# A change to a kernel

A Trainium2 kernel in raw Bass. Each change is traced through the code before it is run; then its result is given, and at the end why.

## The inputs

From the reference program:

~~~python
D_MODEL = 1024
BATCH = 1
SEQ = 512
DEPTH = 2
GRID_W = 64
CTX_LEN = 256
N_EVEN = (DEPTH + 1) // 2
N_ODD = DEPTH // 2
EPS = 1e-6
ROPE_BASE = 10000.0
RET_HEADS = 4
RET_DK = 128
RET_DV = 128
RET_CHUNK = 128
RET_QK = RET_HEADS * RET_DK
RET_VW = RET_HEADS * RET_DV
LRU_WIDTH = 512
LRU_BLOCKS = 8
LRU_BLOCK = LRU_WIDTH // LRU_BLOCKS
LRU_CONV = 4
LRU_C = 8.0
AB_SPLITS = (RET_QK, 2 * RET_QK, 2 * RET_QK + RET_VW, 2 * RET_QK + 2 * RET_VW,
             2 * RET_QK + 2 * RET_VW + LRU_WIDTH)
AB_IN = 2 * RET_QK + 2 * RET_VW + 2 * LRU_WIDTH
AB_MIX = RET_VW + LRU_WIDTH
MLA_HEADS = 16
MLA_NOPE = 64
MLA_ROPE = 32
MLA_V = 64
MLA_Q_RANK = 384
MLA_KV_RANK = 256
MLA_IN = MLA_Q_RANK + MLA_KV_RANK + MLA_ROPE
MLA_Q_BLOCK = 128
MLA_SCALE = (MLA_NOPE + MLA_ROPE) ** -0.5
MOE_GROUPS = 4
MOE_PER_GROUP = 8
MOE_EXPERTS = MOE_GROUPS * MOE_PER_GROUP
MOE_TOPK = 2
MOE_HIDDEN = 512
MOE_BLOCK = 128
kernel_name = 'hybrid_retention_rglru_mla_hmoe_dit'
~~~

The reference program's inputs, by name, type and shape:

~~~text
x: float32 [1, 512, 1024]
c: float32 [1, 1024]
ctx: float32 [1, 256, 1024]
c_ctx: float32 [1024]
ada_w: float32 [2, 1024, 6144]
ada_b: float32 [2, 6144]
norm_g: float32 [2, 2, 1024]
ab_w_in: float32 [1, 1024, 3072]
ab_w_out: float32 [1, 1024, 1024]
ret_decay_logit: float32 [1, 2, 4]
lru_conv_w: float32 [1, 4, 512]
lru_conv_b: float32 [1, 512]
lru_gate_w: float32 [1, 2, 2, 8, 64, 64]
lru_gate_b: float32 [1, 2, 2, 512]
lru_lambda: float32 [1, 2, 512]
mla_w_in: float32 [1, 1024, 672]
mla_q_norm_g: float32 [1, 384]
mla_kv_norm_g: float32 [1, 256]
mla_w_uq: float32 [1, 384, 1536]
mla_w_ukv: float32 [1, 256, 2048]
mla_w_out: float32 [1, 1024, 1024]
moe_group_w: float32 [2, 1024, 4]
moe_group_b: float32 [2, 4]
moe_expert_w: float32 [2, 1024, 32]
moe_expert_b: float32 [2, 32]
moe_w_gate: float32 [2, 32, 1024, 512]
moe_w_up: float32 [2, 32, 1024, 512]
moe_w_down: float32 [2, 32, 512, 1024]
final_norm_g: float32 [1024]
~~~

## The kernel

This version passes the check below. Parts that the changes do not touch are left out, as marked.

~~~python
import math
from contextlib import ExitStack
import numpy as np
import concourse.bass as bass
from concourse import mybir
F32 = mybir.dt.float32
I32 = mybir.dt.int32
ALU = mybir.AluOpType
ACT = mybir.ActivationFunctionType
AX = mybir.AxisListType.X
P = 128
DM = 1024
SEQ = 512
CTX = 256
TOK = CTX + SEQ
DEPTH = 2
KD = DM // P
CT = CTX // P
NT = TOK // P
# ... lines 20 to 22 left out
RH, RD = 4, 128
LW = 512
LT = LW // P
# ... lines 26 to 29 left out
AH, NOPE, ROPE, VD = 16, 64, 32, 64
# ... lines 31 to 33 left out
E = G * EPG
HID = 512
# ... lines 36 to 42 stand in the diff
    def __call__(self, ins):
        self.n += 1
        ins.then_inc(self.sem, 1)
        self.eng.wait_ge(self.sem, self.n)
class Scope:
    def __init__(self, nc, tag):
        self.nc, self.tag, self.stack, self.sems = nc, tag, ExitStack(), []
# ... lines 50 to 57 left out
    def sb(self, name, shape, dt=F32):
        return self.stack.enter_context(self.nc.sbuf_tensor(f"{self.tag}_{name}", shape, dt))
    def ps(self, name, shape, dt=F32):
        return self.stack.enter_context(self.nc.psum_tensor(f"{self.tag}_{name}", shape, dt))
    def sem(self, name):
        self.sems.append(self.nc.alloc_semaphore(f"{self.tag}_{name}"))
        return self.sems[-1]
# ... lines 65 to 67 left out
    V = nc.vector
# ... lines 69 to 88 left out
def carve(space):
    used = [0]
    def piece(_name, shape):
        size = math.prod(shape[1:])
        part = space[:, used[0]:used[0] + size]
        used[0] += size
        if len(shape) == 3:
            return part.rearrange("p (a b) -> p a b", a=shape[1])
        if len(shape) == 4:
            return part.rearrange("p (a b c) -> p a b c", a=shape[1], b=shape[2])
        return part
    return piece
class RowNorm:
    def __init__(self, nc, c, a, s, t0, x_ready, sb):
        self.nc, self.c, self.a, self.t0, self.x_ready, self.T = nc, c, a, t0, x_ready, NT - t0
        T = self.T
        self.g = sb("ng", [P, DM])
        self.junk = sb("njunk", [P, DM])
        self.ms, self.root, self.rstd, self.tmp = (s.sb(n, [P, T]) for n in ("nms", "nroot", "nrstd", "ntmp"))
        self.eps = s.sb("neps", [P, 1])
        self.g_ready, self.eps_set, self.sq_done, self.root_done = (
            s.sem(n) for n in ("norm_g_ready", "norm_eps_set", "norm_sq_done", "norm_root_done"))
# ... lines 111 to 125 left out
    def __init__(self, nc, c, a, s, layer, sub, t0, x_ready, h_out=None, sb=None, hT_free=None,
                 pairs=1, logits=None):
        sb = sb or s.sb
        super().__init__(nc, c, a, s, t0, x_ready, sb)
        self.layer, self.sub, self.h_out, self.hT_free = layer, sub, h_out, hT_free
        self.HB = 2
        self.streams = range(1 if t0 else 2)
        self.mb = sb("nmb", [P, len(self.streams), 2, DM])
        self.h = sb("nh", [P, self.HB, DM])
        self.pairs = pairs
        self.tp = [s.ps(f"ntp{i}", [P, 4, P]) for i in range(2 * pairs)]
        if logits is not None:
            self.lps = logits
            self.rw = sb("nrw", [P, KD, ROUTES])
            self.rb = sb("nrb", [P, ROUTES])
            self.rw_ready, self.lg_done, self.lg_out = (s.sem(n) for n in ("rw_ready", "lg_done", "lg_out"))
        self.m_ready, self.m_done, self.scaled, self.h_done, self.tr_done, self.ev_act, self.ev_dve = (
            s.sem(n) for n in ("norm_m_ready", "norm_m_done", "norm_scaled", "norm_h_done", "norm_tr_done", "norm_ev_act", "norm_ev_dve"))
        self.h_stored = [s.sem(f"norm_h_stored{i}") for i in range(self.HB)]
# ... lines 145 to 151 left out
        for st in self.streams:
# ... lines 153 to 156 left out
        a, layer = self.a, self.layer
# ... lines 158 to 185 left out
        V = self.nc.vector
# ... lines 187 to 190 left out
        for st in self.streams:
# ... lines 192 to 196 left out
        st = 1 if self.t0 + t < CT else 0
# ... lines 198 to 204 left out
    def shift(self, pool, t):
        st = 1 if self.t0 + t < CT else 0
        pool.wait_ge(self.scaled, t + 1)
        h = self.h[:, t % self.HB, :]
        self.nc.gpsimd.tensor_add(h, h, self.mb[:, st, 0, :]).then_inc(self.h_done, 1)
# ... lines 210 to 213 left out
        for half in range(2):
# ... lines 215 to 226 left out
    def second_half(self, eng, t, copy=None):
# ... lines 228 to 244 left out
        rows = a["ctx"][0, t * P:(t + 1) * P, :] if t < CT else a["x"][0, (t - CT) * P:(t - CT + 1) * P, :]
        eng.dma_start(c.X[:, t, :], rows).then_inc(ready[t], 16)
def ab_project(nc, c, a, k, hT, rows, u, yT, space):
    with Scope(nc, "abp") as s:
        S = 2
# ... lines 250 to 253 left out
        NC = NW + LT
        NB = NC + 4 * LT
# ... lines 256 to 265 left out
        R, I = ([RI[:, (2 * n + i) * TOK:(2 * n + i + 1) * TOK] for i in range(2)] for n in range(2))
        xc = s.sb("xc", [P, U_LEN])
# ... lines 268 to 274 stand in the diff
        t2 = gt[:, 0:L2 * RH * RD // 2].rearrange("p (t h n) -> p t h n", t=L2, h=RH)
        AC = 2048
        ROUNDS = DEPTH * 6 * DM // AC
# ... lines 278 to 290 left out
        scale, shift = s.sb("scale", [P, 2, KD]), s.sb("shift", [P, 2, KD])
# ... lines 292 to 299 left out
        gps = [(gates_ctx[:, g, :], gates_lat[g][:]) for g in range(2)]
# ... lines 301 to 325 left out
        ADA_AT = [2 + 7 * r + r // 4 + at for r in range(ROUNDS - 1) for at in (0, 1, 1, 2, 2, 3, 3, 4)]
# ... lines 327 to 342 left out
        def _(sp):
# ... lines 344 to 347 left out
            def ada_chunk(r, kk, buf, ready):
                l, cols = ada_columns(r)
                sp.dma_start(buf, a["ada_w"][l, :, cols].rearrange("(p k) n -> p k n", k=KD)[:, kk, :]).then_inc(ready, 16)
# ... lines 351 to 360 stand in the diff
            block_of(0)
# ... lines 362 to 368 left out
            for dg in range(4):
                for half in range(2):
                    src = a["lru_gate_w"][0, dg // 2, dg % 2].rearrange("(c b) i j -> b i c j", b=2)
# ... lines 372 to 377 stand in the diff
                    if n + S < len(BLOCKS_IN_ORDER):
                        sp.wait_ge(w_free, n + 1)
                        block_of(n + S)
                for n in range(len(ADA_AT)):
                    if ADA_AT[n] == i:
# ... lines 383 to 389 stand in the diff
                            sp.wait_ge(mod_done, r)
                            for st in range(2):
                                sp.dma_start(c.mods[st, l, cols].rearrange("(j n) -> j n", n=512),
                                             bias_rows(bias, st)).then_inc(stored, 16)
# ... lines 394 to 402 stand in the diff
            nc.gpsimd.memset(sT[:], 0.0).then_inc(zeroed, 1)
# ... lines 404 to 421 left out
            for n, (b, lo) in enumerate((b, lo) for b in range(2) for lo in (0, L2)):
                pool.wait_ge(ev_act, C + (b + 1) * NT)
                xr = rows[:, b, CT + lo:CT + lo + L2, :].rearrange("p t (h two n) -> p t h two n", h=RH, two=2)
                x1, x2 = xr[:, :, :, 0, :], xr[:, :, :, 1, :]
# ... lines 426 to 659 left out
    def __init__(self, sync, early, gpsimd, vector, scalar, done):
        self.sync, self.early, self.gpsimd, self.vector, self.scalar, self.done = sync, early, gpsimd, vector, scalar, done
def small_tables(nc, a, k, s, lam, take, dm):
    NZ = 2 * RH + 2 * LT
    z, az, e, q, x2, acc = (take(n, [P, NZ]) for n in ("z", "az", "e", "q", "x2", "acc"))
# ... lines 665 to 667 left out
    ready, io, e_in, e_out, chain, lg_ready, xi_done, dm_done, dcols = (
        s.sem(n) for n in ("ready", "io", "e_in", "e_out", "tchain", "lg_ready", "xi_done", "dm_done", "dcols"))
# ... lines 670 to 690 left out
        link = Chain(dve, chain)
        V = nc.vector
# ... lines 693 to 710 left out
        link(V.scalar_tensor_tensor(out=k.sp[:], in0=acc[:], scalar=2.0, in1=z[:], op0=ALU.mult, op1=ALU.add))
# ... lines 712 to 735 left out
        st = s.sb("st", [P, 2, NT, RH, RD])
# ... lines 737 to 856 left out
        sg = rows[:, 3]
# ... lines 858 to 861 left out
        chain, root_done, r_done, tr, tr_ev, mm, x_done = (
            s.sem(n) for n in ("chain", "root_done", "r_done", "tr", "tr_ev", "mm", "x_done"))
        logits = tp[0][:].rearrange("p h n -> p (h n)")[:, 0:NT * ROUTES].rearrange("p (t n) -> p t n", t=NT)
        norm = NormModulate(nc, c, a, s, 0, 1, 0, lambda eng, t: eng.wait_ge(x_done, 2 * t + 2), c.h_rows,
                            logits=logits)
# ... lines 867 to 943 left out
    st = 1 if t0 + t < CT else 0
    for half in range(2):
# ... lines 946 to 951 left out
    for st in range(streams):
        sp.dma_start(gate[:, st], c.mods[st, layer:layer + 1, (sub * 3 + 2) * DM:(sub * 3 + 3) * DM]
                     .to_broadcast([P, DM])).then_inc(ready, 16)
def ab_layer(nc, c, a, k):
    with Scope(nc, "ab") as s:
        rows = s.sb("rows", [P, 4, NT, QK])
        yT = s.sb("yT", [P, LT, TOK])
        space = s.sb("w", [P, KD * DM])
# ... lines 960 to 963 left out
        gate = s.sb("gate", [P, 2, DM])
# ... lines 965 to 970 left out
def mla_latents(nc, c, a, hT, k):
    IN = QR + KVR + ROPE
    L = NT - CT
    with Scope(nc, "mlat") as s:
        w = k.w_in
        take = carve(k.QT[:].rearrange("p h n -> p (h n)"))
# ... lines 977 to 981 left out
# ... lines 982 to 988 stand in the diff
            s.sem(n) for n in ("g_ready", "mm", "ev", "sq", "root_done", "chain", "rows_done", "qtr",
# ... lines 990 to 1045 left out
        def _(dve):
# ... lines 1047 to 1052 left out
            for t in range(NT):
# ... lines 1054 to 1056 left out
                V.tensor_copy(p[:, t, QR:], ps[t % 2][:, 1, 0:KVR + ROPE]).then_inc(ev, 1)
# ... lines 1058 to 1069 stand in the diff
            link(V.tensor_scalar(ms[:], ms[:], EPS, None, ALU.add))
# ... lines 1071 to 1089 left out
def mla_heads(nc, c, a, k):
    L = NT - CT
# ... lines 1092 to 1096 left out
        cs = s.sb("cs", [P, 2, L, ROPE // 2])
        ta, tb = (s.sb(n, [P, AH, ROPE // 2]) for n in ("ta", "tb"))
        ps = [s.ps(f"ps{i}", [P, 512]) for i in range(8)]
        cs_ready, mm, chain, rot, kr_done = (s.sem(n) for n in ("cs_ready", "mm", "chain", "rot", "kr_done"))
# ... lines 1101 to 1183 left out
    L = NT - CT
# ... lines 1185 to 1188 left out
    R = 3
# ... lines 1190 to 1192 left out
        space = [k.cqT[:].rearrange("p a b -> p (a b)"), k.ckT[:].rearrange("p a b -> p (a b)")]
# ... lines 1194 to 1306 left out
    L = NT - CT
# ... lines 1308 to 1312 left out
        mm, x_done, chain = (s.sem(n) for n in ("mm", "x_done", "chain"))
        logits = s.ps("logits", [P, L, ROUTES])[:]
        norm = NormModulate(nc, c, a, s, 1, 1, CT, lambda eng, t: eng.wait_ge(x_done, 2 * t + 2), c.h_rows,
                            carve(k.KT[:].rearrange("p h n -> p (h n)")), logits=logits)
# ... lines 1317 to 1369 left out
    k.V = s.sb("V", [P, NT, AH * VD])
# ... lines 1371 to 1376 left out
def mla_layer(nc, c, a, k):
    L = NT - CT
    with Scope(nc, "mlak") as s:
        k.gate = s.sb("gate", [P, 1, DM])
# ... lines 1381 to 1391 left out
            mla_output(nc, c, a, k)
# ... lines 1393 to 1399 stand in the diff
    NB = E + OVB
    g4 = [take("g4", [P, T, G]) for i in range(2)]
# ... lines 1402 to 1408 left out
    row, blk = (take(n, [P, 2 * T]) for n in ("row", "blk"))
    cnt, blocks, ends, starts, ioE, onesE = (take(n, [P, E]) for n in ("cnt", "blocks", "ends", "starts", "ioE", "onesE"))
    oute = take_low("oute", [P, OVB, E])
# ... lines 1412 to 1424 stand in the diff
                           allow_small_or_imprecise_dtypes=True).then_inc(io_ready, 1)
        index(iog, [[-1, G]], G)
        index(ioe, [[-1, EPG]], EPG)
# ... lines 1428 to 1435 stand in the diff
        for j in range(1, T):
            nc.tensor.matmul(pps[:, j:, :], c.ones[:], both[:, 0:T - j, :], start=False, stop=(j == T - 1))
        nc.tensor.matmul(cps, c.ones[:], both, start=True, stop=True).then_inc(pos_done, 1)
        pe.wait_ge(hots_done, 2)
        for n in range(2 * T):
            last = nc.tensor.matmul(lps, row_hot[:, n, :], blk_hot[:, n, :], start=(n == 0), stop=(n == 2 * T - 1))
        last.then_inc(list_done, 1)
# ... lines 1443 to 1449 stand in the diff
            link(V.tensor_tensor(tmp, vals, top.to_broadcast([P, T, n]), ALU.is_equal))
# ... lines 1451 to 1459 left out
        link(V.scalar_tensor_tensor(out=e8[3], in0=e8[1], scalar=-1e30, in1=e8[0], op0=ALU.mult, op1=ALU.add))
# ... lines 1461 to 1481 left out
        link(V.scalar_tensor_tensor(out=starts, in0=starts, scalar=float(E - 1), in1=ioE,
                                    op0=ALU.add, op1=ALU.subtract))
        link(V.tensor_tensor(block_of, hot, starts[:, None, :].to_broadcast([P, T, E]), ALU.mult))
# ... lines 1485 to 1490 stand in the diff
            link(V.tensor_reduce(into, chosen.rearrange("p k (t e) -> p (k t) e", e=E), AX, ALU.add))
        V.tensor_tensor(row_hot, iop[:, None, :].to_broadcast([P, 2 * T, P]),
# ... lines 1493 to 1504 stand in the diff
        link(V.tensor_scalar(ove[:, 0:OVB], ove[:, 0:OVB], float(E - 1), None, ALU.min))
        link(V.tensor_copy(ove[:, OVB:OVB + 1], ends[:, E - 1:E]))
# ... lines 1507 to 1513 stand in the diff
    w.g = [s.sb(f"wg{i}", [P, KD, HID]) for i in range(slots)]
# ... lines 1515 to 1520 left out
    for buf, name in ((w.g, "moe_w_gate"), (w.u, "moe_w_up")):
# ... lines 1522 to 1527 left out
class Further:
    def __init__(self, sync, gpsimd, tensor, scalar, vector):
        self.sync, self.gpsimd, self.tensor, self.scalar, self.vector = sync, gpsimd, tensor, scalar, vector
# ... lines 1531 to 1544 stand in the diff
        num = asked(sp)
        with sp.If(num > 0):
            before.weights(sp)
# ... lines 1548 to 1558 stand in the diff
            before.rows(pool)
# ... lines 1560 to 1570 stand in the diff
            with pe.Fori(0, OVB) as b:
                with pe.If(b < num):
                    pe.wait_ge(x_ready, b * 16 + 16)
# ... lines 1574 to 1594 left out
    def scalar(act):
        num = asked(act)
        with act.If(num > 0):
            with act.Fori(0, OVB) as b:
                with act.If(b < num):
                    act.wait_ge(gu, b + 1)
                    nc.scalar.activation(sg[:], gps[:], ACT.Silu).then_inc(sg_done, 1)
# ... lines 1602 to 1608 stand in the diff
                    nc.vector.tensor_copy(xT[:, 0:4, :], xps[0][:])
                    nc.vector.tensor_copy(xT[:, 4:8, :], xps[1][:]).then_inc(xt, 1)
                    dve.wait_ge(sg_done, b + 1)
                    nc.vector.tensor_tensor(h[:], sg[:], ups[:], ALU.mult).then_inc(h_done, 1)
                    dve.wait_ge(htr, b + 1)
                    nc.vector.tensor_copy(hT[:], hps[:]).then_inc(ht, 1)
                    dve.wait_ge(down, b + 1)
                    nc.vector.tensor_copy(y[:, 0:512], yps[0][:])
# ... lines 1617 to 1624 stand in the diff
        LOOPS = (E - 1) // S
# ... lines 1626 to 1631 stand in the diff
        space = c.hT[:].rearrange("p k n -> p (k n)")
        xg = [space[:, i * DM:(i + 1) * DM] for i in range(S)]
        take = carve(space[:, S * DM:])
        xT = take("xT", [P, KD, P])
        sg = take("sg", [P, HID])
        h = take("h", [P, HID])
        hT = take("hT", [P, HT_N, P])
        x_by = [x.rearrange("r (p k) -> r k p", k=KD) for x in xg]
        h_by = h.rearrange("r (k p two) -> r k two p", p=P, two=2)
        xps = [s.ps(f"xps{i}", [P, 4, P]) for i in range(2)]
# ... lines 1642 to 1676 stand in the diff
            with eng.Else():
                with eng.If(rows > Q):
                    work(H)
                with eng.Else():
                    work(Q)
        @block.sync
        def _(sp):
# ... lines 1684 to 1687 left out
            def turn(n, q, i):
                sp.wait_ge(gu_used, n + 1)
                load_gate_up(sp, a, layer, w, n + S, q)
                sp.wait_ge(d_used, n + 1)
                load_down(sp, a, layer, w, n + S, q)
# ... lines 1693 to 1699 left out
# ... lines 1700 to 1719 stand in the diff
            pe.sem_inc(xg_free, S)
            route.tensor(pe)
            pe.wait_ge(route.listed, 1)
# ... lines 1723 to 1729 left out
            def turn(n, q, i, follow=True):
# ... lines 1731 to 1794 left out
        def _(act):
# ... lines 1796 to 1803 stand in the diff
            def turn(n, q, i, follow=True):
                rows = act.value_load(r.cnt[0:1, bass.ds(n, 1)], min_val=0, max_val=TOK)
                def silu(rows):
                    at = 0 if rows == P else H
                    act.wait_ge(gu_used, n + 1)
                    act.wait_ge(h_done, n + 1)
                    if rows == Q:
                        nc.scalar.activation(sg[H:P, 0:HC], gps[0:H, 0:HC], ACT.Silu).then_inc(sg_done, 1)
                        return
# ... lines 1813 to 1827 stand in the diff
                sized(act, rows, rows_out)
            x_copy(0, 0)
            with act.Fori(0, LOOPS) as i:
                for q in range(S):
                    turn(i * S + q, q, i)
# ... lines 1833 to 1840 stand in the diff
            dve.wait_ge(route.listed, 1)
            dve.sem_inc(xt_dve, 1)
            dve.sem_inc(h_done, 1)
# ... lines 1844 to 1849 left out
            def turn(n, q, i, follow=True):
                rows = dve.value_load(r.cnt[0:1, bass.ds(n, 1)], min_val=0, max_val=TOK)
                def hidden(rows):
                    at = 0 if rows == P else H
                    dve.wait_ge(gu_used, n + 1)
                    dve.wait_ge(sg_done, n + 1)
                    if rows == Q:
                        nc.vector.tensor_tensor(h[H:P, 0:HC], sg[H:P, 0:HC], ups[H:P, 0:HC], ALU.mult).then_inc(h_done, 1)
                        return
                    nc.vector.tensor_tensor(h[at:at + rows, :], sg[at:at + rows, :], ups[at:at + rows, :],
                                            ALU.mult).then_inc(h_done, 1)
                def rows_out(rows):
                    at = 0 if rows == P else H
                    dve.wait_ge(htr, n + 1)
                    if rows == Q:
                        nc.vector.tensor_copy(hT.rearrange("p (a b) r -> p b a r", b=2)[:, :, :, 0:Q],
                                              hps[:, 0:2, 0:H].rearrange("p b (a r) -> p b a r", a=2)).then_inc(ht_done, 1)
# ... lines 1867 to 1873 stand in the diff
                        return
                    nc.vector.tensor_copy(y[q][0:rows, 512:1024], yps[1][at:at + rows, :]).then_inc(y_dve, 1)
                sized(dve, rows, hidden)
                if follow:
                    x_copy(n + 1, (q + 1) % S)
                sized(dve, rows, rows_out)
            x_copy(0, 0)
            with dve.Fori(0, LOOPS) as i:
                for q in range(S):
                    turn(i * S + q, q, i)
# ... lines 1884 to 1894 stand in the diff
# ... lines 1895 to 1898 left out
        norm = FinalNorm(nc, c, a, s, t0, tile_done)
        block = s.block()
# ... lines 1901 to 1925 stand in the diff
            nc.scalar.activation(ex[:], r.eshift[:, 0:T], ACT.Exp).then_inc(exp_done, 1)
# ... lines 1927 to 1934 stand in the diff
# ... lines 1935 to 1937 left out
        def _(dve):
# ... lines 1939 to 1947 left out
            for t in range(T + 2):
                if t < T:
# ... lines 1950 to 1959 stand in the diff
# ... lines 1960 to 1964 left out
def combine_into_mla(nc, c, a, r, prefetch):
    T = NT
    layer = 0
# ... lines 1968 to 1974 stand in the diff
# ... lines 1975 to 1983 left out
        norm = RowNorm(nc, c, a, s, 0, lambda eng, t: eng.wait_ge(x_done, t + 1), s.sb)
        block = s.block()
        @block.sync
        def _(sp):
            for st in range(2):
                sp.dma_start(laid[2 * st * KD:(2 * st + 2) * KD, :],
# ... lines 1990 to 2014 stand in the diff
                    act.wait_ge(tr, 2 * (t - 2) + 2)
                nc.scalar.mul(xn[t % 2][:], c.X[:, t, :], norm.rstd[:, t:t + 1]).then_inc(scaled, 1)
# ... lines 2017 to 2044 left out
        def _(dve):
# ... lines 2046 to 2070 left out
            for t in range(T):
# ... lines 2072 to 2081 stand in the diff
            by_columns(0)
            by_columns(1)
        @block.tensor
        def _(pe):
            pe.wait_ge(laid_ready, 48)
            nc.tensor.transpose(cps[:].rearrange("p a k -> p (a k)"), laid[:], c.ident[0:5 * KD, 0:5 * KD]).then_inc(cols_tr, 1)
            for t in range(T):
                pe.wait_ge(scaled, t + 1)
                for half in range(2):
# ... lines 2091 to 2094 left out
                        last = nc.tensor.transpose(tp[2 * (t % 2) + half][:, j, :], xn[t % 2][:, kk * P:(kk + 1) * P], c.ident[:])
# ... lines 2096 to 2102 stand in the diff
    r.gshift = s.sb("gshift", [P, NT, G])
# ... lines 2104 to 2116 left out
class FinalNorm(RowNorm):
    def __init__(self, nc, c, a, s, t0, x_ready):
        super().__init__(nc, c, a, s, t0, x_ready, s.sb)
        self.o = s.sb("o", [P, self.T, DM])
        self.o_done, self.stored = s.sem("o_done"), s.sem("stored")
# ... lines 2122 to 2137 left out
    def shift(self, pool, t):
        pass
# ... lines 2140 to 2142 left out
def backbone(nc, a, out):
# ... lines 2144 to 2152 stand in the diff
        c.lg = s.sb("lg", [P, NT, ROUTES])
        c.ident, c.ones, c.before = (s.sb(n, [P, P]) for n in ("ident", "ones", "before"))
        c.x_ready = s.sem("x_ready")
# ... lines 2156 to 2158 left out
            k.sp = s1.sb("sp", [P, 2 * RH + 2 * LT])
# ... lines 2160 to 2204 left out
~~~

## The check

Each version is built for the chip and then run in the instruction-level simulator with its race detector on. The run must end, and the outputs must be finite and agree with the reference within bounds. A version can fail by a data race, a semaphore race, a deadlock, NaN or inf, wrong values, a read of memory that it has not written, or a refusal by the build. The simulator fills memory that was never written with NaN and refuses most reads of bytes that still belong to an earlier tile. The race detector takes semaphore waits and drains, with what follows from them, as order. Queue order serves between TensorE's matmuls and transposes, except in the row-tile case below; on another engine it does not order a compute instruction's write after an earlier compute instruction's read, whatever the distance. It also counts as data races, when nothing orders them, two engines on one PSUM bank and 32-partition quadrant, reads included; two matmuls from different row tiles of one tiling mode into one bank and quadrant; and two Pool instructions in which different Q7 cores both read or both write the same 16 partitions, the cores being counted from each operand's start partition. A wait on an engine's compute instruction covers its earlier compute instructions. Most reads of SBUF or PSUM bytes last written under another tensor's name are refused, padding included.

## Change 1, to the kernel above

~~~diff
--- before.py
+++ after.py
@@ -36,7 +36,8 @@
 HT_N = HID // P
 CAP = P
 ROUTES = G + E
-BLOCKS = E + 2 * NT - 1
+NONE = 4096
+SPARE = 2 * TOK
 class Chain:
     def __init__(self, eng, sem, base=0):
         self.eng, self.sem, self.n = eng, sem, base
@@ -268,7 +269,7 @@
         q = xc[:, 0:TOK]
         gt = s.sb("gt", [P, TOK])
         n4 = s.sb("n4", [P, 2 * LT])
-        zero = s.sb("zero", [P, DM // 4])
+        zero = s.sb("zero", [1, DM // 4])
         cs = s.sb("cs", [P, 2, NT - CT, RD // 2])
         L2 = (NT - CT) // 2
         t1 = s.sb("t1", [P, L2, RH, RD // 2])
@@ -351,10 +352,6 @@
             def ring_chunk(n):
                 if n < len(ADA_AT):
                     ada_chunk(1 + n // KD, n % KD, ada_ring[n % RING], ring_ready[n % RING])
-            def clear_slots(b):
-                lo = 0 if b >= E else P // 4
-                sp.dma_start(c.ys[b * P + lo:(b + 1) * P, :].rearrange("p (a n) -> p a n", a=4),
-                             zero[lo:, None, :].to_broadcast([P - lo, 4, DM // 4])).then_inc(z_stored, 16)
             load_rows(sp, c, a, x_in)
             for kk in range(KD):
                 ada_chunk(0, kk, ada_first[kk], first_ready[kk])
@@ -372,6 +369,8 @@
                     sp.dma_start(gw[half * LB:(half + 1) * LB, dg, :, half * LB:(half + 1) * LB],
                                  src[half]).then_inc(gw_ready, 16)
             sp.wait_ge(z_set, 1)
+            sp.dma_start(c.h_rows[TOK:TOK + 1, :].rearrange("p (a n) -> p a n", a=4),
+                         zero[:, None, :].to_broadcast([1, 4, DM // 4])).then_inc(z_stored, 16)
             for i in range(len(groups)):
                 if last_of_block(i):
                     n = BLOCKS_IN_ORDER.index(groups[i][0])
@@ -383,7 +382,6 @@
                         if n + RING < len(ADA_AT):
                             sp.wait_ge(ring_used, n + 1)
                             ring_chunk(n + RING)
-                        clear_slots(n)
                         if n % KD == KD - 1:
                             r = 1 + n // KD
                             l, cols = ada_columns(r)
@@ -394,9 +392,7 @@
                             sp.wait_ge(stored, 32 * r)
                             if r + 1 < ROUNDS:
                                 load_bias(sp, r + 1, bias, b_ready)
-            for b in range(len(ADA_AT), BLOCKS):
-                clear_slots(b)
-            sp.wait_ge(z_stored, 16 * BLOCKS)
+            sp.wait_ge(z_stored, 16)
         @block.gpsimd
         def _(pool):
             link = Chain(pool, pchain)
@@ -982,7 +978,7 @@
         root, rstd, tmp, width = (s.sb(n, [P, 2, NT]) for n in ("root", "rstd", "tmp", "width"))
         eps = s.sb("eps", [P, 1])
         cs = s.sb("cs", [P, 2, L, ROPE // 2])
-        ta, tb = s.sb("ta", [P, L, ROPE // 2]), s.sb("tb", [P, L, ROPE // 2])
+        ta, tb = take("ta", [P, L, ROPE // 2]), take("tb", [P, L, ROPE // 2])
         ps = [s.ps(f"ps{i}", [P, 2, 512]) for i in range(2)]
         tq, tk, tr_ = (s.ps(n, [P, 4, P]) for n in ("tq", "tk", "tr"))
         g_ready, mm, ev, sq, root_done, chain, rows_done, qtr, ktr, rtr, q_ev, k_ev, r_ev, set_ = (
@@ -1058,12 +1054,12 @@
             dve.wait_ge(g_ready, 48)
             x1, x2 = (p[:, CT:, QR + KVR + i * (ROPE // 2):QR + KVR + (i + 1) * (ROPE // 2)] for i in range(2))
             dve.wait_ge(ev, NT)
-            link(V.tensor_tensor(ta[:], x1, cs[:, 1], ALU.mult))
-            link(V.tensor_tensor(tb[:], x2, cs[:, 1], ALU.mult))
+            link(V.tensor_tensor(ta, x1, cs[:, 1], ALU.mult))
+            link(V.tensor_tensor(tb, x2, cs[:, 1], ALU.mult))
             link(V.tensor_tensor(x1, x1, cs[:, 0], ALU.mult))
             link(V.tensor_tensor(x2, x2, cs[:, 0], ALU.mult))
-            link(V.tensor_tensor(x1, x1, tb[:], ALU.subtract))
-            link(V.tensor_tensor(x2, x2, ta[:], ALU.add))
+            link(V.tensor_tensor(x1, x1, tb, ALU.subtract))
+            link(V.tensor_tensor(x2, x2, ta, ALU.add))
             dve.wait_ge(root_done, 2)
             link(V.reciprocal(rstd[:], root[:]))
             link(V.tensor_tensor(ms[:], ms[:], width[:], ALU.mult))
@@ -1393,7 +1389,7 @@
 class Routing:
     def __init__(self, gpsimd, tensor, vector, listed):
         self.gpsimd, self.tensor, self.vector, self.listed = gpsimd, tensor, vector, listed
-def routing(nc, c, layer, t0, r, s, take, take_low, banks):
+def routing(nc, c, layer, t0, r, s, take, take_low, low_set, banks):
     T = NT - t0
     OVB = T * 2 - 1
     STEPS = T - 1
@@ -1412,13 +1408,14 @@
     ove = take("ove", [P, OVB + 1])
     iog, ioe = take("iog", [P, G]), take("ioe", [P, EPG])
     iob, iop = take("iob", [P, NB]), take("iop", [P, P])
-    tokid = take("tokid", [P, T])
+    rowid = take("rowid", [P, 2, T])
+    limit = take("limit", [P, 1])
     row_hot = take_low("row_hot", [P, 2 * T, P])
     blk_hot = take_low("blk_hot", [P, 2 * T, NB])
     pps, cps = (b[:, 0:T * E].rearrange("p (t e) -> p t e", t=T) for b in banks[0:2])
     lps = banks[2][:, 0:NB]
-    io_ready, m_done, pos_done, chain, hots_done, list_done, listed = (
-        s.sem(n) for n in ("io_ready", "m_done", "pos_done", "rchain", "hots_done", "list_done", "listed"))
+    io_ready, limit_set, m_done, pos_done, chain, hots_done, list_done, listed = (
+        s.sem(n) for n in ("io_ready", "limit_set", "m_done", "pos_done", "rchain", "hots_done", "list_done", "listed"))
     def gpsimd(pool):
         def index(out, pattern, base, mult=0):
             nc.gpsimd.iota(out, pattern=pattern, base=base, channel_multiplier=mult,
@@ -1428,8 +1425,12 @@
         index(ioE, [[1, E]], 0)
         index(iob, [[1, NB]], 0)
         index(iop, [[1, P]], 0)
-        index(tokid, [[P, T]], t0 * P, 1)
+        index(rowid, [[1, 2], [2 * P, T]], 2 * t0 * P - NONE, 2)
         nc.gpsimd.memset(onesE, 1.0).then_inc(io_ready, 1)
+        nc.gpsimd.memset(limit, float(NONE)).then_inc(limit_set, 1)
+        pool.wait_ge(limit_set, 1)
+        nc.gpsimd.affine_select(out=limit, in_=limit, compare_op=ALU.is_ge, fill=float(SPARE), base=P - 2,
+                                pattern=[[0, 1]], channel_multiplier=-1).then_inc(io_ready, 1)
     def tensor(pe):
         pe.wait_ge(m_done, 1)
         nc.tensor.matmul(pps, c.before[:], both, start=True, stop=(T == 1))
@@ -1443,7 +1444,7 @@
     def vector(dve):
         link = Chain(dve, chain)
         V = nc.vector
-        dve.wait_ge(io_ready, 7)
+        dve.wait_ge(io_ready, 8)
         gl, el = c.lg[:, 0:T, 0:G], c.lg[:, 0:T, G:]
         def first_hot(out, vals, top, order, tmp, best, n):
             link(V.tensor_reduce(top[:, :, 0], vals, AX, ALU.max))
@@ -1485,6 +1486,7 @@
         link(V.tensor_tensor(block_of, block_of, ioE[:, None, :].to_broadcast([P, T, E]), ALU.add))
         link(V.tensor_tensor(block_of, block_of, nb, ALU.add))
         link(V.scalar_tensor_tensor(out=pos, in0=nb, scalar=-float(CAP), in1=pos, op0=ALU.mult, op1=ALU.add))
+        dve.wait_ge(low_set, 1)
         for of, into in ((pos, row), (block_of, blk)):
             flat = of.rearrange("p t e -> p (t e)")
             link(V.tensor_tensor(chosen, pick, flat[:, None, :].to_broadcast([P, 2, T * E]), ALU.mult))
@@ -1493,12 +1495,8 @@
                         row[:, :, None].to_broadcast([P, 2 * T, P]), ALU.is_equal).then_inc(hots_done, 1)
         link(V.tensor_tensor(blk_hot, iob[:, None, :].to_broadcast([P, 2 * T, NB]),
                              blk[:, :, None].to_broadcast([P, 2 * T, NB]), ALU.is_equal))
-        for k in range(2):
-            half = blk_hot[:, k * T:(k + 1) * T, :]
-            ins = V.tensor_tensor(half, half, tokid[:, :, None].to_broadcast([P, T, NB]), ALU.mult)
-            ins.then_inc(hots_done, 1) if k else link(ins)
-        link(V.scalar_tensor_tensor(out=r.slot[:, 0:2 * T], in0=blk, scalar=float(CAP), in1=row,
-                                    op0=ALU.mult, op1=ALU.add))
+        V.tensor_tensor(blk_hot, blk_hot, rowid.rearrange("p k t -> p (k t)")[:, :, None].to_broadcast([P, 2 * T, NB]),
+                        ALU.mult).then_inc(hots_done, 1)
         link(V.tensor_tensor(oute, ends[:, None, :].to_broadcast([P, OVB, E]),
                              iob[:, 0:OVB, None].to_broadcast([P, OVB, E]), ALU.is_le))
         link(V.tensor_reduce(ove[:, 0:OVB], oute, AX, ALU.add))
@@ -1507,7 +1505,8 @@
         link(V.tensor_copy(r.more[:, 0:OVB + 1], ove))
         link(V.tensor_copy(r.cnt[:], cnt))
         dve.wait_ge(list_done, 1)
-        V.tensor_copy(r.tok[:, 0:NB], lps).then_inc(listed, 1)
+        link(V.tensor_scalar(r.row[:, 0:NB], lps, float(NONE), limit[:, 0:1], ALU.add, ALU.min))
+        V.tensor_scalar(r.tok[:, 0:NB], r.row[:, 0:NB], 1, None, ALU.arith_shift_right).then_inc(listed, 1)
     return Routing(gpsimd, tensor, vector, listed)
 def expert_weights(s, slots):
     w = Box()
@@ -1531,14 +1530,13 @@
 def further_blocks(nc, c, a, layer, t0, r, s, buf, before):
     T = NT - t0
     OVB = T * 2 - 1
-    wg, wu, wd, idx, spare, xg, xT, sg, h, hT, y, xps, gps, ups, hps, yps = buf
+    wg, wu, wd, idx, idy, spare, xg, xT, sg, h, hT, y, xps, gps, ups, hps, yps = buf
     w_ready, idx_done, x_ready, xtr, xt, gu, sg_done, h_done, htr, ht, down, y_done, stored = (
         s.sem(n) for n in ("m_w_ready", "m_idx_done", "m_x_ready", "m_xtr", "m_xt", "m_gu", "m_sg_done", "m_h_done",
                            "m_htr", "m_ht", "m_down", "m_y_done", "m_stored"))
     wg_e = a["moe_w_gate"][layer].rearrange("e (k p) n -> e p k n", p=P)
     wu_e = a["moe_w_up"][layer].rearrange("e (k p) n -> e p k n", p=P)
     wd_e = a["moe_w_down"][layer].rearrange("e (k p) n -> e p k n", p=P)
-    ys = c.ys.rearrange("(b p) n -> b p n", p=P)
     def asked(eng):
         return eng.value_load(r.more[0:1, OVB:OVB + 1], min_val=0, max_val=OVB)
     def sync(sp):
@@ -1548,11 +1546,10 @@
             with sp.Fori(0, OVB) as b:
                 with sp.If(b < num):
                     e = sp.value_load(r.more[0:1, bass.ds(b, 1)], min_val=0, max_val=E - 1)
+                    sp.wait_ge(y_done, b + 1)
                     sp.dma_start(wg[:], wg_e[bass.ds(e, 1)].rearrange("o p k n -> (o p) k n")).then_inc(w_ready, 16)
                     sp.dma_start(wu[:], wu_e[bass.ds(e, 1)].rearrange("o p k n -> (o p) k n")).then_inc(w_ready, 16)
                     sp.dma_start(wd[:], wd_e[bass.ds(e, 1)].rearrange("o p k n -> (o p) k n")).then_inc(w_ready, 16)
-                    sp.wait_ge(y_done, b + 1)
-                    sp.dma_start(ys[bass.ds(b + E, 1)].rearrange("o p n -> (o p) n"), y[:]).then_inc(stored, 16)
     def gpsimd(pool):
         num = asked(pool)
         with pool.If(num > 0):
@@ -1560,11 +1557,16 @@
             with pool.Fori(0, OVB) as b:
                 with pool.If(b < num):
                     nc.gpsimd.tensor_copy(idx[:], r.tok[:, bass.ds(b + E, 1)]).then_inc(idx_done, 1)
-                    pool.wait_ge(idx_done, b + 1)
+                    nc.gpsimd.tensor_copy(idy[:], r.row[:, bass.ds(b + E, 1)]).then_inc(idx_done, 1)
+                    pool.wait_ge(idx_done, b * 2 + 2)
                     nc.gpsimd.tensor_tensor(spare[:], spare[:], spare[:], ALU.add)
-                    nc.gpsimd.indirect_dma_start(xg[:], None, c.h_rows[:, :],
-                                                 bass.IndirectOffsetOnAxis(idx[:], 0)).then_inc(x_ready, 16)
+                    nc.gpsimd.indirect_dma_start(xg[:], None, c.h_rows[:, :], bass.IndirectOffsetOnAxis(idx[:], 0),
+                                                 bounds_check=TOK, oob_is_err=False).then_inc(x_ready, 16)
+                    pool.wait_ge(y_done, b + 2)
+                    nc.gpsimd.indirect_dma_start(c.ys[:, :], bass.IndirectOffsetOnAxis(idy[:], 0), y[:], None,
+                                                 bounds_check=SPARE, oob_is_err=False).then_inc(stored, 16)
                     pool.wait_ge(stored, b * 16 + 16)
+                    nc.gpsimd.tensor_tensor(spare[:], spare[:], spare[:], ALU.add)
     def tensor(pe):
         num = asked(pe)
         with pe.If(num > 0):
@@ -1602,7 +1604,6 @@
     def vector(dve):
         num = asked(dve)
         with dve.If(num > 0):
-            before.stores(dve)
             with dve.Fori(0, OVB) as b:
                 with dve.If(b < num):
                     dve.wait_ge(xtr, b + 1)
@@ -1617,8 +1618,8 @@
                     nc.vector.tensor_copy(y[:, 512:1024], yps[1][:]).then_inc(y_done, 1)
     return Further(sync, gpsimd, tensor, scalar, vector)
 class Before:
-    def __init__(self, weights, rows, stores):
-        self.weights, self.rows, self.stores = weights, rows, stores
+    def __init__(self, weights, rows):
+        self.weights, self.rows = weights, rows
 def experts(nc, c, a, layer, t0, r, w, prefetch):
     with Scope(nc, f"exp{layer}") as s:
         S = len(w.g)
@@ -1626,6 +1627,7 @@
         H, Q = P // 2, P // 4
         HC = HID // 2
         idx = [s.sb(f"idx{i}", [P, 1], I32) for i in range(S)]
+        idy = [s.sb(f"idy{i}", [P, 1], I32) for i in range(S)]
         y_space = s.sb("y", [P, S * DM])
         y = [y_space[:, i * DM:(i + 1) * DM] for i in range(S)]
         spare = s.sb("spare", [1, 1])
@@ -1642,35 +1644,24 @@
         gps, ups = s.ps("gps", [P, HID]), s.ps("ups", [P, HID])
         hps = s.ps("hps", [P, HT_N, P])
         yps = [s.ps(f"yps{i}", [P, 512]) for i in range(2)]
-        route = routing(nc, c, layer, t0, r, s, carve(space[:, S * DM:]), carve(y_space[:]),
+        y_set = s.sem("y_set")
+        route = routing(nc, c, layer, t0, r, s, carve(space[:, S * DM:]), carve(y_space[:]), y_set,
                         (gps, ups, hps[:].rearrange("p k n -> p (k n)")))
         x_ready = [s.sem(f"x_ready{i}") for i in range(S)]
-        y_free = [s.sem(f"y_free{i}") for i in range(S)]
-        (gu_used, d_used, idx_done, xg_set, xg_free, xt_act, xt_dve, xtr, sg_done, h_done, htr, ht_done,
-         y_act, y_dve) = (s.sem(n) for n in (
-             "gu_used", "d_used", "idx_done", "xg_set", "xg_free", "xt_act", "xt_dve", "xtr", "sg_done",
-             "h_done", "htr", "ht_done", "y_act", "y_dve"))
+        stored = [s.sem(f"stored{i}") for i in range(S)]
+        (gu_used, d_used, idx_done, idy_done, xg_set, xg_free, xt_act, xt_dve, xtr, sg_done, h_done, htr, ht_done,
+         y_act, y_dve, y_free) = (s.sem(n) for n in (
+             "gu_used", "d_used", "idx_done", "idy_done", "xg_set", "xg_free", "xt_act", "xt_dve", "xtr", "sg_done",
+             "h_done", "htr", "ht_done", "y_act", "y_dve", "y_free"))
         def all_used(sp):
             sp.wait_ge(gu_used, E)
             sp.wait_ge(d_used, E)
         def all_turned(pool):
             pool.wait_ge(xtr, E)
-        def all_stored(dve):
-            dve.wait_ge(y_free[0], 16 * (len(range(0, E, S)) + 1))
         more = further_blocks(nc, c, a, layer, t0, r, s,
-                              (w.g[0], w.u[0], w.d[0], idx[0], spare, xg[0], xT, sg, h, hT, y[0], xps, gps, ups, hps, yps),
-                              Before(all_used, all_turned, all_stored))
+                              (w.g[0], w.u[0], w.d[0], idx[0], idy[0], spare, xg[0], xT, sg, h, hT, y[0], xps, gps, ups, hps, yps),
+                              Before(all_used, all_turned))
         block = s.block()
-        ys = c.ys.rearrange("(b p) n -> b p n", p=P)
-        def turns(eng, turn):
-            with eng.Fori(0, LOOPS) as i:
-                for q in range(S):
-                    turn(i * S + q, q, i)
-            for n in range(LOOPS * S, E):
-                turn(n, n % S, n // S)
-        def by_rows(eng, n, work):
-            rows = eng.value_load(r.cnt[0:1, bass.ds(n, 1)], min_val=0, max_val=TOK)
-            sized(eng, rows, work)
         def sized(eng, rows, work):
             with eng.If(rows > H):
                 work(P)
@@ -1700,20 +1691,40 @@
         def _(pool):
             route.gpsimd(pool)
             nc.gpsimd.memset(spare[:], 0.0)
+            nc.gpsimd.memset(y_space[:], 0.0).then_inc(y_set, 1)
             for x in xg:
                 nc.gpsimd.memset(x, 0.0).then_inc(xg_set, 1)
             pool.wait_ge(xg_set, S)
             pool.wait_ge(route.listed, 1)
-            def turn(n, q, i):
+            def gather(n, q):
                 pool.wait_ge(xg_free, n + 1)
                 nc.gpsimd.tensor_copy(idx[q][:], r.tok[:, bass.ds(n, 1)]).then_inc(idx_done, 1)
                 pool.wait_ge(idx_done, n + 1)
                 nc.gpsimd.tensor_tensor(spare[:], spare[:], spare[:], ALU.add)
-                def gather(rows):
-                    nc.gpsimd.indirect_dma_start(xg[q][0:rows, :], None, c.h_rows[:, :],
-                                                 bass.IndirectOffsetOnAxis(idx[q][0:rows, :], 0)).then_inc(x_ready[q], 16)
-                by_rows(pool, n, gather)
-            turns(pool, turn)
+                nc.gpsimd.indirect_dma_start(xg[q], None, c.h_rows[:, :], bass.IndirectOffsetOnAxis(idx[q][:], 0),
+                                             bounds_check=TOK, oob_is_err=False).then_inc(x_ready[q], 16)
+            def scatter(n, q, i):
+                nc.gpsimd.tensor_copy(idy[q][:], r.row[:, bass.ds(n, 1)]).then_inc(idy_done, 1)
+                pool.wait_ge(idy_done, n + 1)
+                nc.gpsimd.tensor_tensor(spare[:], spare[:], spare[:], ALU.add)
+                pool.wait_ge(y_act, n + 2)
+                pool.wait_ge(y_dve, n + 2)
+                nc.gpsimd.indirect_dma_start(c.ys[:, :], bass.IndirectOffsetOnAxis(idy[q][:], 0), y[q], None,
+                                             bounds_check=SPARE, oob_is_err=False).then_inc(stored[q], 16)
+                pool.wait_ge(stored[q], i * 16 + 16)
+                nc.gpsimd.tensor_tensor(spare[:], spare[:], spare[:], ALU.add).then_inc(y_free, 1)
+            LEAD = S + 1
+            for n in range(LEAD):
+                gather(n, n % S)
+            PAIRS = (E - LEAD) // S
+            with pool.Fori(0, PAIRS) as i:
+                for q in range(S):
+                    gather(i * S + (q + LEAD), (q + LEAD) % S)
+                    scatter(i * S + q, q, i)
+            for n in range(PAIRS * S, E):
+                if n + LEAD < E:
+                    gather(n + LEAD, (n + LEAD) % S)
+                scatter(n, n % S, n // S)
             more.gpsimd(pool)
         @block.tensor
         def _(pe):
@@ -1796,8 +1807,7 @@
             act.wait_ge(route.listed, 1)
             act.sem_inc(xt_act, 1)
             act.sem_inc(y_act, 1)
-            for free in y_free:
-                act.sem_inc(free, 16)
+            act.sem_inc(y_free, S)
             def x_copy(n, q):
                 act.wait_ge(xtr, n + 1)
                 nc.scalar.copy(xT[:, 0:4, :], xps[0][:]).then_inc(xt_act, 1)
@@ -1813,15 +1823,12 @@
                     nc.scalar.activation(sg[at:at + rows, :], gps[0:rows, :], ACT.Silu).then_inc(sg_done, 1)
                 def rows_out(rows):
                     act.wait_ge(d_used, n + 1)
-                    act.wait_ge(y_free[q], i * 16 + 16)
+                    act.wait_ge(y_free, n + 1)
                     if rows == Q:
                         nc.scalar.copy(y[q][0:Q, 0:HC], yps[0][0:Q, 0:HC])
                         nc.scalar.copy(y[q][0:Q, HC:2 * HC], yps[0][Q:2 * Q, 0:HC]).then_inc(y_act, 1)
                     else:
                         nc.scalar.copy(y[q][0:rows, 0:512], yps[0][0:rows, :]).then_inc(y_act, 1)
-                    act.wait_ge(y_act, n + 2)
-                    act.wait_ge(y_dve, n + 2)
-                    act.dma_start(ys[bass.ds(n, 1), 0:rows].rearrange("o p n -> (o p) n"), y[q][0:rows, :]).then_inc(y_free[q], 16)
                 sized(act, rows, silu)
                 if follow:
                     x_copy(n + 1, (q + 1) % S)
@@ -1833,8 +1840,6 @@
             for n in range(LOOPS * S, E):
                 turn(n, n % S, n // S, follow=n + 1 < E)
             more.scalar(act)
-            for q in range(S):
-                act.wait_ge(y_free[q], 16 * (len(range(q, E, S)) + 1))
         @block.vector
         def _(dve):
             route.vector(dve)
@@ -1867,7 +1872,7 @@
                     else:
                         nc.vector.tensor_copy(hT[:, :, 0:rows], hps[:, :, 0:rows]).then_inc(ht_done, 1)
                     dve.wait_ge(d_used, n + 1)
-                    dve.wait_ge(y_free[q], i * 16 + 16)
+                    dve.wait_ge(y_free, n + 1)
                     if rows == Q:
                         nc.vector.tensor_copy(y[q][0:Q, 2 * HC:3 * HC], yps[1][H:H + Q, 0:HC])
                         nc.vector.tensor_copy(y[q][0:Q, 3 * HC:4 * HC], yps[1][H + Q:P, 0:HC]).then_inc(y_dve, 1)
@@ -1884,11 +1889,18 @@
             for n in range(LOOPS * S, E):
                 turn(n, n % S, n // S, follow=n + 1 < E)
             more.vector(dve)
+def load_pairs(eng, c, t0, t, y_pair, x_done, got):
+    n = len(y_pair)
+    if t >= n:
+        eng.wait_ge(x_done, t - n + 1)
+    rows = c.ys[2 * (t0 + t) * P:2 * (t0 + t + 1) * P, :].rearrange("(p k) n -> p (k n)", k=2)
+    eng.dma_start(y_pair[t % n][:], rows).then_inc(got[t % n], 16)
 def combine(nc, c, a, layer, t0, r, prefetch=None):
     T = NT - t0
     with Scope(nc, f"comb{layer}") as s:
         YB = 3
-        y = [[s.sb(f"y{b}{k}", [P, DM]) for k in range(2)] for b in range(YB)]
+        y_pair = [s.sb(f"y{b}", [P, 2 * DM]) for b in range(YB)]
+        y = [[pair[:, k * DM:(k + 1) * DM] for k in range(2)] for pair in y_pair]
         got = [s.sem(f"got{b}") for b in range(YB)]
         weighed, x_done, chain = s.sem("weighed"), s.sem("x_done"), s.sem("chain")
         gate = s.sb("gate", [P, 1 if t0 else 2, DM])
@@ -1901,25 +1913,15 @@
         @block.sync
         def _(sp):
             load_gates(sp, c, gate, gate_ready, layer, 1, 1 if t0 else 2)
-            sp.wait_ge(got[0], 32)
+            sp.wait_ge(got[0], 16)
             norm.load(sp)
             if prefetch:
                 prefetch(sp)
             norm.store(sp)
         @block.gpsimd
         def _(pool):
-            for t in range(T + 1):
-                if t < T:
-                    if t >= YB:
-                        pool.wait_ge(x_done, t - YB + 1)
-                    for k in range(2):
-                        nc.gpsimd.indirect_dma_start(y[t % YB][k][:], None, c.ys[:, :],
-                                                     bass.IndirectOffsetOnAxis(r.slot[:, k * T + t:k * T + t + 1], 0)
-                                                     ).then_inc(got[t % YB], 16)
-                if t >= 3:
-                    norm.shift(pool, t - 3)
-            for t in range(T - 2, T):
-                norm.shift(pool, t)
+            for t in range(T):
+                load_pairs(pool, c, t0, t, y_pair, x_done, got)
         @block.scalar
         def _(act):
             nc.scalar.activation(r.gshift[:, 0:T, :], r.gshift[:, 0:T, :], ACT.Exp).then_inc(exp_done, 1)
@@ -1927,8 +1929,8 @@
             act.wait_ge(w_done, 1)
             for t in range(T + 2):
                 if t < T:
-                    act.wait_ge(got[t % YB], 32 * (t // YB + 1))
-                    nc.scalar.mul(y[t % YB][0][:], y[t % YB][0][:], r.w[:, 0, t:t + 1]).then_inc(weighed, 1)
+                    act.wait_ge(got[t % YB], 16 * (t // YB + 1))
+                    nc.scalar.mul(y[t % YB][0], y[t % YB][0], r.w[:, 0, t:t + 1]).then_inc(weighed, 1)
                 if 1 <= t <= T:
                     norm.square(act, t - 1)
                 if t >= 2:
@@ -1950,10 +1952,10 @@
                     st = 1 if t0 + t < CT else 0
                     y0, y1 = y[t % YB]
                     dve.wait_ge(weighed, t + 1)
-                    link(V.scalar_tensor_tensor(out=y0[:], in0=y1[:], scalar=r.w[:, 1, t:t + 1], in1=y0[:],
+                    link(V.scalar_tensor_tensor(out=y0, in0=y1, scalar=r.w[:, 1, t:t + 1], in1=y0,
                                                 op0=ALU.mult, op1=ALU.add))
-                    link(V.tensor_tensor(y0[:], y0[:], gate[:, st, :], ALU.mult))
-                    V.tensor_tensor(c.X[:, t0 + t, :], c.X[:, t0 + t, :], y0[:], ALU.add).then_inc(x_done, 1)
+                    link(V.tensor_tensor(y0, y0, gate[:, st, :], ALU.mult))
+                    V.tensor_tensor(c.X[:, t0 + t, :], c.X[:, t0 + t, :], y0, ALU.add).then_inc(x_done, 1)
                 if t == 1:
                     norm.prepare(dve)
                 if 1 <= t <= T:
@@ -1968,7 +1970,8 @@
     PARTS = ((1, 0, CTX), (0, CTX, SEQ))
     with Scope(nc, f"comb{layer}") as s:
         YB = 3
-        y = [[s.sb(f"y{b}{k}", [P, DM]) for k in range(2)] for b in range(YB)]
+        y_pair = [s.sb(f"y{b}", [P, 2 * DM]) for b in range(YB)]
+        y = [[pair[:, k * DM:(k + 1) * DM] for k in range(2)] for pair in y_pair]
         got = [s.sem(f"got{b}") for b in range(YB)]
         gate = s.sb("gate", [P, 2, DM])
         gs, ex = s.sb("gs", [P, T]), s.sb("ex", [P, T])
@@ -1990,25 +1993,20 @@
                              c.mods[st, 1, 0:2 * DM].rearrange("(k p) -> k p", p=P)).then_inc(laid_ready, 16)
             sp.dma_start(laid[4 * KD:, :], a["norm_g"][1, 0].rearrange("(k p) -> k p", p=P)).then_inc(laid_ready, 16)
             load_gates(sp, c, gate, gate_ready, layer, 1, 2)
-            sp.wait_ge(got[0], 32)
+            sp.wait_ge(got[0], 16)
             prefetch(sp)
         @block.gpsimd
         def _(pool):
             for t in range(T):
-                if t >= YB:
-                    pool.wait_ge(x_done, t - YB + 1)
-                for k in range(2):
-                    nc.gpsimd.indirect_dma_start(y[t % YB][k][:], None, c.ys[:, :],
-                                                 bass.IndirectOffsetOnAxis(r.slot[:, k * T + t:k * T + t + 1], 0)
-                                                 ).then_inc(got[t % YB], 16)
+                load_pairs(pool, c, 0, t, y_pair, x_done, got)
         @block.scalar
         def _(act):
             nc.scalar.activation(r.gshift[:, 0:T, :], r.gshift[:, 0:T, :], ACT.Exp).then_inc(exp_done, 1)
             nc.scalar.activation(ex[:], r.eshift[:, 0:T], ACT.Exp).then_inc(exp_done, 1)
             act.wait_ge(w_done, 1)
             def weigh(t):
-                act.wait_ge(got[t % YB], 32 * (t // YB + 1))
-                nc.scalar.mul(y[t % YB][0][:], y[t % YB][0][:], r.w[:, 0, t:t + 1]).then_inc(weighed, 1)
+                act.wait_ge(got[t % YB], 16 * (t // YB + 1))
+                nc.scalar.mul(y[t % YB][0], y[t % YB][0], r.w[:, 0, t:t + 1]).then_inc(weighed, 1)
             def scale(t):
                 act.wait_ge(rstd_done, t + 1)
                 if t >= 2:
@@ -2072,10 +2070,10 @@
                 st = 1 if t < CT else 0
                 y0, y1 = y[t % YB]
                 dve.wait_ge(weighed, t + 1)
-                link(V.scalar_tensor_tensor(out=y0[:], in0=y1[:], scalar=r.w[:, 1, t:t + 1], in1=y0[:],
+                link(V.scalar_tensor_tensor(out=y0, in0=y1, scalar=r.w[:, 1, t:t + 1], in1=y0,
                                             op0=ALU.mult, op1=ALU.add))
-                link(V.tensor_tensor(y0[:], y0[:], gate[:, st, :], ALU.mult))
-                V.tensor_tensor(c.X[:, t, :], c.X[:, t, :], y0[:], ALU.add).then_inc(x_done, 1)
+                link(V.tensor_tensor(y0, y0, gate[:, st, :], ALU.mult))
+                V.tensor_tensor(c.X[:, t, :], c.X[:, t, :], y0, ALU.add).then_inc(x_done, 1)
                 if t >= 1:
                     inverse(t - 1)
             inverse(T - 1)
@@ -2096,7 +2094,7 @@
                     last.then_inc(tr, 1)
 def routed(s):
     r = Box()
-    r.slot = s.sb("slot", [P, 2 * NT], I32)
+    r.row = s.sb("row", [P, E + 2 * NT], I32)
     r.tok = s.sb("tok", [P, E + 2 * NT], I32)
     r.more = s.sb("more", [P, 2 * NT], I32)
     r.cnt = s.sb("cnt", [P, E], I32)
@@ -2144,9 +2142,8 @@
     c = Box()
     c.out = out
     c.mods = nc.dram_tensor("mods", (2, DEPTH, 6 * DM), F32, kind="Internal").ap()
-    c.h_rows = nc.dram_tensor("h_rows", (TOK, DM), F32, kind="Internal").ap()
-    slots = (E + 2 * NT - 1) * P
-    c.ys = nc.dram_tensor("ys", (slots, DM), F32, kind="Internal").ap()
+    c.h_rows = nc.dram_tensor("h_rows", (TOK + 1, DM), F32, kind="Internal").ap()
+    c.ys = nc.dram_tensor("ys", (SPARE + 1, DM), F32, kind="Internal").ap()
     with Scope(nc, "all") as s:
         c.X = s.sb("X", [P, NT, DM])
         c.hT = s.sb("hT", [P, KD, TOK])
~~~

### Trace

1. The hunks in order.
 - `BLOCKS` goes; `NONE = 4096` and `SPARE = 2 * TOK` = 1536 come.
 - `zero` shrinks to `[1, 256]`. `clear_slots` goes; one DMA zeroes row 768 of `c.h_rows`, and the `z_stored` target becomes 16.
 - `ta`, `tb` move into the carve of `k.QT`.
 - Routing: `rowid`, `limit`, `low_set`; `io_ready` target 7 to 8; `blk_hot` is multiplied once; `r.row` and a shifted `r.tok` replace `r.slot`.
 - `further_blocks`: `idy`, a Pool scatter, new `y_done` waits, and no `before.stores(dve)`.
 - `experts`: gathers of all rows, Pool scatters, a single `y_free`, per-slot `stored`, and a memset of `y_space`.
 - `combine` and `combine_into_mla`: plain pair loads, with `got` at 16 per use.
 - DRAM: `h_rows` has 769 rows and `ys` has 1537.

2. Is the row number right? `index(rowid, [[1, 2], [2 * P, T]], 2 * t0 * P - NONE, 2)` gives k + 256t + 2p + 256·t0 − 4096, which is 2·token + k − 4096. The flattening `(k t)` matches entry k·T + t of `blk_hot`. An occupied slot yields its row after adding 4096; an empty one yields 4096. `affine_select` keeps 4096 where 126 − p ≥ 0 and fills 1536 at p = 127. Thus an empty slot becomes 4096, or 1536 at partition 127, and its shifted token is 2048 or 768. Row 768 of `h_rows` is the one zeroed. The values are exact in fp32, and `limit` is an fp32 per-partition scalar beside an immediate, which VectorE accepts.

3. Are the routing counts met? The old 7 comprises six iotas and `onesE`; `affine_select` makes 8. It waits on `limit_set` after the memset. `hots_done` gets 1 from `row_hot` and 1 from the single multiply, so `pe.wait_ge(hots_done, 2)` is met. `r.row` is written through `link` before the shift reads it.

4. What is S? For T = 6, `row_hot` is 1536 columns, `blk_hot` 12·43 = 516 and `oute` 352: 2404 for these three. That exceeds 2·1024, so S ≥ 3. With S = 4, `space` would leave 2048 columns for the 2560 of `xT`, `sg`, `h` and `hT`; hence S = 3. The routing carve grows by 7 columns; its full list is left out, so its total cannot be formed.

5. Does the memset of `y_space` race with the low pieces? `nc.gpsimd.memset(y_space[:], 0.0).then_inc(y_set, 1)` is matched by `dve.wait_ge(low_set, 1)` ahead of `chosen` and the printed low pieces. Any earlier use of another low piece would be in left-out lines.

6. The Pool loop. LEAD = 4, PAIRS = (32 − 4)//3 = 9. Gathers 0 to 3 come first; the loop does gathers 4 to 30 and scatters 0 to 26; the tail does gather 31 at n = 27 and scatters 27 to 31. Gather 3 waits for `xg_free` 4: the preset 3 plus the transpose of block 0. Gather 4 waits for 5, block 1 transposed, which does not need scatter 0. Scatter 0 waits for `y_act` and `y_dve` at 2, the same thresholds that the removed ScalarE store used. Block 3 writes `y[0]` only at `y_free` 4, the preset 3 plus one finished scatter. A middle trip, i = 4, q = 1, gathers block 17 into slot 2 and scatters block 13 from slot 1; the indices agree. No cycle here.

7. Could `y_free` be a semaphore race? ScalarE adds 3, while Pool adds only after `y_act` reached 2, which follows that addition. Every Pool scatter waits for its `stored[q]` at i·16 + 16 before the next, so repeated writes of row 1536 in `ys` do not overlap. `idx[q]` is reused after `xg_free`, whose transpose waited for the gather.

8. Is `spare` ordered? Within a scatter, the second addition follows `pool.wait_ge(stored[q], ...)` on a DMA issued after the first, and each later first addition follows an `idx_done` or `idy_done` wait on a later Pool copy. Whether the wait on the DMA covers the first addition rests on the rule that a wait on an engine's compute instruction covers its earlier compute instructions; this is a small remaining risk.

9. Are there reads of unwritten bytes? `y_space` and `xg` are both set before the full 128-row DMAs. The two chosen experts of each token fill rows 0 to 1535 of `ys` in layer 0, and 512 to 1535 in layer 1, which starts its reads at 2·2·128 = 512. The spare row is never read.

10. The further blocks. SP now runs `sp.wait_ge(y_done, b + 1)` before its three weight loads. At b = 0 it needs `y_done` ≥ 1. Who gives that first 1? The only printed increment is VectorE's `nc.vector.tensor_copy(y[:, 512:1024], yps[1][:]).then_inc(y_done, 1)`, after `dve.wait_ge(down, b + 1)`. The down product needs the weights, announced by `w_ready`, which SP has not yet loaded. `before.stores(dve)` was removed and nothing stands in its place; the vector part goes from `with dve.If(num > 0):` straight to `Fori`. SP, Pool, PE and ScalarE likewise have no preset before their loops.

11. Could a preset hide in the left-out PE body? That body is unchanged and lies within `with pe.If(b < num)`. The old SP waited for `y_done` at b + 1 as the sign that y of block b was written; a preset would have released that store too early. Pool's new `pool.wait_ge(y_done, b + 2)` asks for 2 at b = 0, where one block supplies only 1. Both waits are therefore one too high, and SP, PE, VectorE and Pool stop on the first further block.

12. Is this path taken? It runs when `r.more[0:1, OVB:OVB + 1]` is above 0, so when some expert has more than 128 rows. 1536 assignments over 32 experts average 48, and the shared shift and scale of the modulation skew the choice. The inputs are not printed, so this stays undecided.

13. The combines. `load_pairs` waits for `x_done` t − 2 before reusing slot t % 3; at t = 5 it waits for 3, so tile 2 is consumed. ScalarE waits for 16·(t//3 + 1), one DMA per use. The dropped `norm.shift` is `pass` in `FinalNorm`. `ta` and `tb` use 128 columns of `k.QT`; the carve total there is left out.

14. Weighing: the main routing, gather, scatter and combine paths close on their lines. The one definite fault is step 10, certain whenever any expert overflows 128 rows and harmless otherwise; the race of step 8 is much less likely. The forecast is that the run stops in `further_blocks`, with SP at `y_done` ≥ 1, with a substantial chance that no expert overflows and the version passes.

Verdict before the run: it deadlocks (chance of passing: 45 in 100).

### Result

The version failed with a data race.

~~~text
RaceCondition: Single-core race (core 0)
READ(exp0_spare) without proper synchronization with prior op WRITE(exp0_spare) which is Pool instruction #121, but this READ is only synchronized with Pool instructions through #120.
Prior Instruction I-2999 :  PL TensorTensor wait:S[exp0_idy_done]>=R[Pool_tmp_2996] out=[dt.float32@exp0_spare_set:[[1, 1], [1, 1]]] in=[dt.float32@exp0_spare_set:[[1, 1], [1, 1]], dt.float32@exp0_spare_set:[[1, 1], [1, 1]]] op=AluOpType.add 
Current Instruction I-3012 :  PL TensorTensor wait:S[exp0_stored0]>=R[Pool_tmp_3009] out=[dt.float32@exp0_spare_set:[[1, 1], [1, 1]]] in=[dt.float32@exp0_spare_set:[[1, 1], [1, 1]], dt.float32@exp0_spare_set:[[1, 1], [1, 1]]] op=AluOpType.add  update:S[exp0_y_free]++1
~~~

## Trying a fix

Step 8 named it: #121 is scatter's first addition into `spare`; the `idy_done` wait covers only #120, the copy, and `stored0` counts the DMA. `further_blocks` repeats the slip. A second cell separates the additions without new waits. Step 10's missing `y_done` preset is mended too.

~~~diff
--- before.py
+++ after.py
@@ -1531,5 +1531,5 @@
     T = NT - t0
     OVB = T * 2 - 1
-    wg, wu, wd, idx, idy, spare, xg, xT, sg, h, hT, y, xps, gps, ups, hps, yps = buf
+    wg, wu, wd, idx, idy, spare, spent, xg, xT, sg, h, hT, y, xps, gps, ups, hps, yps = buf
     w_ready, idx_done, x_ready, xtr, xt, gu, sg_done, h_done, htr, ht, down, y_done, stored = (
         s.sem(n) for n in ("m_w_ready", "m_idx_done", "m_x_ready", "m_xtr", "m_xt", "m_gu", "m_sg_done", "m_h_done",
@@ -1567,5 +1567,5 @@
                                                  bounds_check=SPARE, oob_is_err=False).then_inc(stored, 16)
                     pool.wait_ge(stored, b * 16 + 16)
-                    nc.gpsimd.tensor_tensor(spare[:], spare[:], spare[:], ALU.add)
+                    nc.gpsimd.tensor_tensor(spent[:], spent[:], spent[:], ALU.add)
     def tensor(pe):
         num = asked(pe)
@@ -1605,4 +1605,5 @@
         num = asked(dve)
         with dve.If(num > 0):
+            dve.sem_inc(y_done, 1)
             with dve.Fori(0, OVB) as b:
                 with dve.If(b < num):
@@ -1631,5 +1632,6 @@
         y_space = s.sb("y", [P, S * DM])
         y = [y_space[:, i * DM:(i + 1) * DM] for i in range(S)]
-        spare = s.sb("spare", [1, 1])
+        spares = s.sb("spare", [1, 2])
+        spare, spent = spares[:, 0:1], spares[:, 1:2]
         space = c.hT[:].rearrange("p k n -> p (k n)")
         xg = [space[:, i * DM:(i + 1) * DM] for i in range(S)]
@@ -1660,5 +1662,5 @@
             pool.wait_ge(xtr, E)
         more = further_blocks(nc, c, a, layer, t0, r, s,
-                              (w.g[0], w.u[0], w.d[0], idx[0], idy[0], spare, xg[0], xT, sg, h, hT, y[0], xps, gps, ups, hps, yps),
+                              (w.g[0], w.u[0], w.d[0], idx[0], idy[0], spare, spent, xg[0], xT, sg, h, hT, y[0], xps, gps, ups, hps, yps),
                               Before(all_used, all_turned))
         block = s.block()
@@ -1691,5 +1693,5 @@
         def _(pool):
             route.gpsimd(pool)
-            nc.gpsimd.memset(spare[:], 0.0)
+            nc.gpsimd.memset(spares[:], 0.0)
             nc.gpsimd.memset(y_space[:], 0.0).then_inc(y_set, 1)
             for x in xg:
@@ -1713,5 +1715,5 @@
                                              bounds_check=SPARE, oob_is_err=False).then_inc(stored[q], 16)
                 pool.wait_ge(stored[q], i * 16 + 16)
-                nc.gpsimd.tensor_tensor(spare[:], spare[:], spare[:], ALU.add).then_inc(y_free, 1)
+                nc.gpsimd.tensor_tensor(spent[:], spent[:], spent[:], ALU.add).then_inc(y_free, 1)
             LEAD = S + 1
             for n in range(LEAD):
~~~

The two additions touch different bytes. Each addition into `spent` follows a wait on an index copy issued after the previous one, and the `xg_set` wait covers the memset. The preset makes `y_done` b + 1 before block b finishes and b + 2 after it, as SP and Pool ask. Four more bytes of SBUF are a small risk; a fault in a scatter, combine or left-out carve that the race hid is a larger one. Chance of passing: 70 in 100.

The patched version passed the check.

The patched version passed, so the split of `spare` and `spent` clears the reported pair and no later fault stopped this check; it was not run on a chip. The two cells keep the additions on separate bytes without a new wait, at the cost of one more element; as the reported pair looks harmless on a chip, the split only quiets the check. The run does not show whether a further block ran, so neither the `further_blocks` split nor `dve.sem_inc(y_done, 1)` is proven alone.

## Why change 1 failed

The deciding rule is the check's: a wait on an engine's compute instruction covers that engine's earlier compute instructions, and queue order alone does not serve on Pool. `stored` is raised by the DMA, and the counts waited for on `y_act` and `y_dve` do not depend on the addition. Before the change each addition on `spare` came after an `idx_done` wait on a Pool copy issued later than the previous addition.

On a chip the reported pair looks harmless: both additions use one element on one Q7 core, which by the GPSIMD page of the Trainium skill takes its shares in turn, and `spare` is always 0 + 0. Only the checker objects.

The trace in hindsight. Step 8 reached the right pair and left it as "a small remaining risk". It left open whether a wait on a DMA that Pool issued might count as a wait on Pool's earlier compute instructions. The printed code shows `.then_inc(stored[q], 16)` on the DMA and no increment on the addition before it. Step 8 did not visit the same shape in `further_blocks`.

Step 14 then ranked wrongly: the pair occurs in every run at the first scatter, while the deadlock needs an expert with more than 128 rows. Its statements that the scatter path closes on its lines and that step 10 is the one definite fault are false under this check.

The missing first `y_done` of steps 10 and 11 is supported by the printed lines; the failing run stopped before reaching it, and the patched version adds `dve.sem_inc(y_done, 1)`. No run shows that stop, in the simulator or on a chip. Other counts recomputed hold: 9 pairs, gathers 4 to 30, 2404 columns for `row_hot`, `blk_hot` and `oute`.

To carry over. When a compute instruction is added after a wait on a DMA's semaphore, on an engine other than TensorE, check whether it shares bytes with an earlier compute instruction of that engine, where either of the two writes them: the DMA's completion alone does not cover the earlier instruction, so another wait or an explicit drain has to, or the bytes must be kept apart.
